# A change to a kernel

A Trainium2 kernel in raw Bass. Each change is traced through the code before it is run; then its result is given, and at the end why.

## The inputs

From the reference program:

~~~python
D_MODEL = 1024
BATCH = 1
SEQ = 128
DEPTH = 2
DEC_BATCH = 1
DEC_SEQ = 512
PAST_LEN = 128
GRID_W = 64
HEAD_DIM = 64
H_A = 6
NA_ROWS = 8
NA_COLS = 16
NA_QCOLS = 16
NA_KCOLS = 32
H_B = 4
DQK_B = 32
DV_B = 64
H_C = 6
KV_C = 2
MIX_WIDTH = H_A * HEAD_DIM + H_B * DV_B + H_C * HEAD_DIM
IN_SIZES = (H_A * HEAD_DIM, H_A * HEAD_DIM, H_A * HEAD_DIM,
            H_B * 2 * DQK_B, H_B * 2 * DQK_B, H_B * DV_B,
            H_C * HEAD_DIM, KV_C * HEAD_DIM, KV_C * HEAD_DIM)
IN_WIDTH = sum(IN_SIZES)
N_KEYS = 128
N_EXPERTS = N_KEYS * N_KEYS
PEER_HEADS = 8
PEER_TOPK = 16
PEER_DQ = 256
PEER_TOK_BLOCK = 128
Q_BLOCK = 128
ROPE_THETA = 10000.0
EPS = 1e-6
kernel_name = "hybrid_dit_prefix_natten_diff_gqa_peer"
_drawn_inputs = setup_inputs
def setup_inputs(seed: int = 0) -> dict:
    key = jax.random.key(seed)
    ks = jax.random.split(key, 24)
    f32 = jnp.float32
    def nrm(k, shape, s=1.0):
        return jax.random.normal(k, shape, f32) * s
    return {
        "x_prompt": nrm(ks[0], (BATCH, SEQ, D_MODEL)),
        "x_sample": nrm(ks[1], (DEC_BATCH, DEC_SEQ, D_MODEL)),
        "cache_a_k": nrm(ks[2], (DEC_BATCH, DEPTH, PAST_LEN, H_A, HEAD_DIM)),
        "cache_a_v": nrm(ks[3], (DEC_BATCH, DEPTH, PAST_LEN, H_A, HEAD_DIM)),
        "cache_b_k": nrm(ks[4], (DEC_BATCH, DEPTH, PAST_LEN, H_B, 2, DQK_B)),
        "cache_b_v": nrm(ks[5], (DEC_BATCH, DEPTH, PAST_LEN, H_B, DV_B)),
        "cache_c_k": nrm(ks[6], (DEC_BATCH, DEPTH, PAST_LEN, KV_C, HEAD_DIM)),
        "cache_c_v": nrm(ks[7], (DEC_BATCH, DEPTH, PAST_LEN, KV_C, HEAD_DIM)),
        "c": nrm(ks[8], (DEC_BATCH, D_MODEL)),
        "c_ctx": nrm(ks[9], (D_MODEL,)),
        "w_mod": nrm(ks[10], (DEPTH, D_MODEL, 6 * D_MODEL), 0.5 * D_MODEL ** -0.5),
        "b_mod": nrm(ks[11], (DEPTH, 6 * D_MODEL), 0.02),
        "norm_g": 1.0 + nrm(ks[12], (DEPTH, 2, D_MODEL), 0.1),
        "w_in": nrm(ks[13], (DEPTH, D_MODEL, IN_WIDTH), D_MODEL ** -0.5),
        "w_out": nrm(ks[14], (DEPTH, MIX_WIDTH, D_MODEL), MIX_WIDTH ** -0.5),
        "na_rpb": nrm(ks[15], (DEPTH, H_A, 2 * NA_ROWS - 1, 2 * NA_COLS - 1), 0.1),
        "diff_lambda": nrm(ks[16], (DEPTH, 4, DQK_B), 0.1),
        "diff_subln": 1.0 + nrm(ks[17], (DEPTH, DV_B), 0.1),
        "gqa_qk_norm": 1.0 + nrm(ks[18], (DEPTH, 2, HEAD_DIM), 0.1),
        "peer_wq": nrm(ks[19], (DEPTH, D_MODEL, PEER_HEADS * PEER_DQ), D_MODEL ** -0.5),
        "peer_keys": nrm(ks[20], (DEPTH, PEER_HEADS, 2, N_KEYS, PEER_DQ // 2), (PEER_DQ // 2) ** -0.5),
        "peer_u": nrm(ks[21], (DEPTH, N_EXPERTS, D_MODEL), D_MODEL ** -0.5),
        "peer_v": nrm(ks[22], (DEPTH, N_EXPERTS, D_MODEL), PEER_HEADS ** -0.5),
        "final_g": 1.0 + nrm(ks[23], (D_MODEL,), 0.1),
    }
def setup_inputs(seed=0):
    import zlib
    import numpy as np
    out = dict(_drawn_inputs(seed))
    spreads = {}
    factors = {'cache_a_k': 3.011,
     'cache_c_k': 6.179,
     'cache_c_v': 5.4,
     'na_rpb': 8.0,
     'diff_lambda': 6.379,
     'diff_subln': 2.975}
    for name, (base, spread) in spreads.items():
        noise = np.random.default_rng([zlib.crc32(name.encode()), seed]).standard_normal(out[name].shape)
        drawn = base * np.exp(spread * noise) if base else spread * noise
        out[name] = jnp.asarray(drawn.astype(out[name].dtype))
    for name, factor in factors.items():
        out[name] = (out[name] * factor).astype(out[name].dtype)
    return out
~~~

## The kernel

This version passes the check below. Parts that the changes do not touch are left out, as marked.

~~~python
import math
from contextlib import ExitStack
import numpy as np
import concourse.bass as bass
from concourse import mybir
F32 = mybir.dt.float32
U32 = mybir.dt.uint32
ALU = mybir.AluOpType
ACT = mybir.ActivationFunctionType
AX_X = mybir.AxisListType.X
P = 128
D = 1024
HP = P // 2
KC = D // P
L = 2
# ... lines 16 to 24 left out
NQK = 14
VW = 768
NV = VW // P
NWIN = NQK + NV
# ... lines 29 to 39 left out
NMOD = 48
MQ = 4
MW = KC * P // MQ
NCHUNK = NMOD // 8
# ... lines 44 to 52 left out
COLS = [("bmod", L * NMOD), ("gain", L * 2 * KC), ("fgain", KC), ("qkgain", L * 2), ("subln", L)]
def offsets(parts):
    out, at = {}, 0
    for name, n in parts:
# ... lines 57 to 62 left out
def attention_plan():
    maps, items, units = [], [], []
    for kind, chunks in (("A", 3), ("B", 2), ("C", 3)):
        for ch in range(chunks):
            for t in range(LT):
                for hh in range(2):
                    per = 2 if kind == "B" else 1
                    for c in range(per):
# ... lines 71 to 75 left out
                        else:
                            q, k, kp, kn, cc = CQ + ch, CK, 64 * hh, 64, 0
                        maps.append(dict(kind=kind, q=q, k=k, kp=kp, kn=kn, cc=cc, t=t, c=c,
                                         head=2 * ch + hh, item=len(items)))
                    vcol = {"A": 64 * (2 * ch + hh), "B": 384 + 64 * (2 * ch + hh), "C": 640 + 64 * hh}[kind]
                    items.append(dict(kind=kind, t=t, hh=hh, vcol=vcol, last=len(maps) - 1,
                                      first=len(maps) - per, unit=len(units)))
                units.append(dict(t=t, chunk={"A": 0, "B": 3, "C": 5}[kind] + ch, last=len(items) - 1))
    return maps, items, units
def span(m):
    return COL_SPAN[m["t"]][0:2] if m["kind"] == "A" else (0, NLAT)
def width(m):
    return span(m)[1] + NCTX
MAPS, ITEMS, UNITS = attention_plan()
NMAP, NITEM, NUNIT = len(MAPS), len(ITEMS), len(UNITS)
# ... lines 91 to 98 stand in the diff
ROOT_AT = BSUM_AT + 3
O_AT = 5 * 512 + 192
BY_LAST = {it["last"]: i for i, it in enumerate(ITEMS)}
UNIT_BY_LAST = {ITEMS[u["last"]]["last"]: i for i, u in enumerate(UNITS)}
def pair_items(k):
    return [BY_LAST[n] for n in (2 * k, 2 * k + 1) if n in BY_LAST] if 0 <= k < NPAIR else []
def turn_wide(i):
    return width(ITEMS[i]) == TOK
def turn_at(i):
    return 4 * 512 if ITEMS[i]["hh"] == 0 else 5 * 512 + 384 if turn_wide(i) else 6 * 512
def turn_place(i, b):
    return (b + 1) % NB if ITEMS[i]["hh"] and turn_wide(i) else b
def turn_order(items):
    inner = [(i, b) for i in items for b in range(min(width(ITEMS[i]) // P, NB - 1))]
    return inner, [(i, NB - 1) for i in items if turn_wide(i)]
def narrow(k):
    return width(MAPS[2 * k]) <= 512
def score_home(k, x):
    return 2 * x + (k % 2 if narrow(k) else 0)
def score_free(k):
    if k == 0 or (k == 1 and narrow(0) and narrow(1)):
        return None
    return k - 2 if narrow(k) and narrow(k - 1) else k - 1
def pair_unit(k):
    return UNIT_BY_LAST.get(2 * k + 1) if 0 <= k < NPAIR else None
def shares(n, places):
    return [(i + 1) * n // places - i * n // places for i in range(places)]
FRONT_BLOCKS = ([0] * 3 + [2] * 10 + [0] * 13 + [2] * 4 + [0] * 3 + [2] * 8 + [0])
FRONT = len(FRONT_BLOCKS)
PICKS = (24, 39)
# ... lines 129 to 147 stand in the diff
    at = {}
    if l + 1 < L:
        spots = [FRONT_FIRST + FRONT_GAP * n for n in range(FRONT)]
        spots += [SLOTS * (LT - 1) + PICK_FIRST + int(PICK_GAP * n) for n in range(PICKS[l + 1])]
    else:
        spots = [FRONT_FIRST + FRONT_GAP * n for n in range(3)]
    for g in spots:
        place = divmod(g + later, SLOTS)
        at[place] = at.get(place, 0) + 1
    return at
ROW_CALLS = [dict(P=[0] + [0] * 13 + [2] * 4 + [3] * 3, A=shares(68, NPAIR), O=[3, 2, 2, 2, 2, 2, 2, 3] + [2],
                  Q=shares(24, HC)),
             dict(P=[0] + shares(28, NWIN), A=shares(60, NPAIR), O=shares(12, KC) + [0], Q=shares(29, HC))]
assert all(sum(map(sum, x.values())) == SLOTS + 1 for x in ROW_CALLS)
def norm_calls(ni):
    l, half = divmod(ni, 2)
# ... lines 164 to 167 left out
def ctx_buffers(l):
    phase = [("A" if k < A_PAIRS else "B") if p == "A" else p for p in "PAOQ"
             for k, n in enumerate(ROW_CALLS[l][p]) for _ in range(n)]
    sets = {"P": (0, 1, 2, 7, 8), "A": (0, 1, 2, 3, 8), "B": (0, 1, 2, 3, 4, 5), "O": (0, 1, 2, 3, 4, 5),
            "Q": (0, 1, 2, 6, 7, 8)}
    buf, before, enters, last = [], [], [], {}
    for s in range(SLOTS):
        now = set.intersection(*(set(sets[phase[min(max(s + x, 0), SLOTS - 1)]]) for x in range(-6, CTX_LAG + 2)))
        b = min(sorted(now), key=lambda x: last.get(x, -1))
        buf.append(b)
        before.append(last.get(b))
        enters.append(phase[s] == "Q" and b > 5 and (b not in last or phase[last[b]] != "Q"))
        last[b] = s
    return buf, before, enters, phase
CTX_BUF = [ctx_buffers(l) for l in range(L)]
# ... lines 183 to 211 stand in the diff
            for step in front_blocks(l + 1):
                plan += step
    return {key: n for n, key in enumerate(plan)}
BLOCK = block_plan()
ORDER = list(BLOCK)
def ctx_uses():
    uses = []
    for l in range(L + 1):
        if l:
            uses += [("sum", l, h) for h in range(2)]
        uses.append(("sq", l, 0))
        if l == L:
            break
        uses += [("proj", l, 0), ("proj", l, 1), ("cn", l, 0)] + [("proj", l, g) for g in (2, 3, 4)]
        for kind, n in (("A", 2), ("B", 4), ("C", 2)):
# ... lines 227 to 231 left out
        uses += [("q", l, 0), ("q", l, 1), ("ks", l, 0), ("q", l, 2), ("ks", l, 1), ("q", l, 3), ("ks", l, 2),
                 ("ks", l, 3)]
# ... lines 234 to 241 left out
def build(nc, a):
    with ExitStack() as ctx:
        def sb(name, shape, dt=F32):
            return ctx.enter_context(nc.sbuf_tensor(name, shape, dt))
        def sem(name):
            return ctx.enter_context(nc.semaphore(name))
# ... lines 248 to 251 left out
        modT = sb("modT", [P, L, NMOD, 2])
# ... lines 253 to 262 left out
        def at(off, *shape):
            n = int(np.prod(shape))
            assert off + n <= WORK
# ... lines 266 to 298 left out
        assert KEYS + HC * P <= H_AT
# ... lines 300 to 308 left out
        assert o + 1920 + 2 * HEADS <= act_at
# ... lines 310 to 317 left out
        assert X_AT + 2 * D + 7 * P <= TAIL
        def front_space(h_, qk_, v_, prob_, probT_, o_, keys_, scores_):
            return dict(h=at(h_, KC, P), qk=at(qk_, NQK, P), v=at(v_, VW), prob=at(prob_, KC, P),
                        probT=at(probT_, 6, P), sd=at(probT_, 4 * P), o=at(o_, KC, P), keys=at(keys_, HC, P),
                        scores=at(scores_, HC, P), qT=at(prob_, 2, 4, P), cvar=at(prob_ + 4 * P, 4 * P),
                        bvar=at(h_, 3, 2 * P))
        spaces = [front_space(R_AT, R_AT + 1024, R_AT + 2816, R_AT + 3584, R_AT + 4608, O_AT_ + 3 * D, O_AT_,
                              O_AT_ + 2 * D)]
        spaces += [front_space(0, 8192, KEYS, 1024, KEYS + 768, TAIL, 2048, 4096) for _ in range(L)]
        picks = [pick_space(R_AT + 1024, R_AT + 5120, TAIL + 512)] + [lat_pick] * L
        KEYS_BEFORE = [None] + [LT * l - (l - 1) - 3 for l in range(1, L)]
        psum = ctx.enter_context(nc.psum_tensor("psum", [P, 8, 512], F32))
        flat = psum[:].rearrange("p b n -> p (b n)")
        pair = [psum[:, 2 * i:2 * i + 2, :].rearrange("p b n -> p (b n)") for i in range(3)]
        def mod_home(l, c):
# ... lines 333 to 339 stand in the diff
            return psum[:, 3 + p % 2, :]
        def con(name, p=P):
            return const[0:p, CO[name]:CO[name] + dict(CONSTS)[name]]
        iota4 = con("iota16").unsqueeze(1).unsqueeze(1).to_broadcast([P, 2, TOPK, TOPK])
        def tab(name):
            return table[:, TO[name]:TO[name] + 512]
        def col(name, i):
            return cols[:, FO[name] + i:FO[name] + i + 1]
        inputs_in = sem("inputs_in")
        residual_in = sem("residual_in")
        silu_exp = sem("silu_exp")
        c_ready = sem("c_ready")
        lam_sum = sem("lam_sum")
        lam_exp = sem("lam_exp")
        lam_ready = sem("lam_ready")
        mod_row = sem("mod_row")
        mod_turned = sem("mod_turned")
        mod_read = sem("mod_read")
# ... lines 358 to 433 left out
        def rd(*key):
            return ctx_read[USE[key] % 2], USE[key] // 2 + 1
        def cbank(*key):
            return psum[:, 6 + USE[key] % 2, :]
# ... lines 438 to 443 left out
        PROJ = NWIN + HC
# ... lines 445 to 447 left out
        def row_count(l, m):
            before = l * sum(x % NBUF == m % NBUF for x in range(SLOTS * LT))
# ... lines 450 to 452 left out
        def go(front, n):
            for _ in range(n):
                next(front)
        block = ctx.enter_context(nc.Block())
        @block.sync
        def _(sp):
# ... lines 459 to 462 left out
            def keys_and_values(l):
                C = spaces[l]
                sp.wait_ge(*rd("proj", l, 4))
# ... lines 466 to 473 left out
            weights = {"mod": a["w_mod"], "win": a["w_in"], "wout": a["w_out"], "wq": a["w_query"],
# ... lines 475 to 484 left out
            sp.dma_start(a["out_yT"][:, :, 0:NLAT], h).then_inc(y_stored, 16)
            sp.wait_ge(y_stored, 16 * 2)
            sp.wait_ge(kv_stored, 16 * 4 * L)
        @block.tensor
        def _(pe):
            def take(*key):
                n = BLOCK[key]
                pe.wait_ge(landed[n % RING], 16 * (n // RING + 1))
                return ring[:, n % RING]
            def release(last, *key):
                last.then_inc(freed[BLOCK[key] % RING], 1)
            def mod_tile(l, j):
                c, k = j // KC, j % KC
                w = take("mod", l, j).rearrange("p c m -> p (c m)")
# ... lines 499 to 505 stand in the diff
                release(last, "mod", l, j)
            def mod_turn(l, c):
                pe.wait_ge(mod_row, NCHUNK * l + c + 1)
                if NCHUNK * l + c:
                    pe.wait_ge(mod_read, NCHUNK * l + c)
                out = mod_home(l, c)[1]
                for i in range(KC):
                    last = pe.transpose(out[:, 2 * i:2 * i + 2], mrow[0:2, i * P:(i + 1) * P],
                                        const[0:2, CO["ident"]:CO["ident"] + 2])
                last.then_inc(mod_turned, 1)
            def square_sum(ni, c):
                pe.wait_ge(sq_ready, KC * ni + c + 1)
                pe.matmul(psum[:, 2, :], con("ones"), sq[:, c % 2, :], start=(c == 0),
                          stop=(c == KC - 1)).then_inc(sum_step, 1)
# ... lines 520 to 522 left out
            def opening():
                for c in range(KC):
                    square_sum(0, c)
                    for j in (2 * c, 2 * c + 1):
                        mod_tile(0, j)
                    if c == 5:
                        mod_turn(0, 0)
                mod_turn(0, 1)
            def post(l, p):
                what, ch = POST[p]
                if p >= 2:
                    pe.wait_ge(post_fin, POSTS * l + p - 1)
                if l == 0 and p == 1:
                    pe.wait_ge(mod_read, 4)
                if what == "norm":
                    pe.wait_ge(c_sq, 4 * l + ch + 1)
                    pe.matmul(psum[:, 2, :], con("pairsum"), sq[:, ch % 2, :], start=True,
                              stop=True).then_inc(post_mm, 1)
                else:
                    pe.wait_ge(proj_evac, PROJ * l + ch + 1)
# ... lines 543 to 549 stand in the diff
                    w = take("win", l, i)
                    out = psum[:, i % 2, :]
                    for k in range(KC):
                        if i == 0:
                            pe.wait_ge(h_done, KC * 2 * l + k + 1)
                        if i < NQK:
                            last = pe.matmul(out, w[:, k, :], h[:, k, :], start=(k == 0), stop=(k == KC - 1))
                        elif k % 2:
                            t = k // 2
                            for x in range(KC):
                                last = pe.matmul(out[:, t * P:(t + 1) * P], h[:, x, t * P:(t + 1) * P], w[:, x, :],
                                                 start=(x == 0), stop=(x == KC - 1))
                        if k == KC - 1:
                            release(last, "win", l, i)
# ... lines 564 to 577 stand in the diff
                for k in range(NPAIR + 2):
                    n = 2 * k
                    if k < NPAIR:
                        if score_free(k) is not None:
                            pe.wait_ge(exp_done, NMAP * l + 2 * score_free(k) + 2)
                        two = [(MAPS[n + x], score(k, x)) for x in range(2)]
                        last = [None, None]
                        for lat in range(2):
                            for x, (m, ps) in enumerate(two):
                                kp, kn, t = m["kp"], m["kn"], m["t"]
                                q = qk[kp:kp + kn, m["q"], t * P:(t + 1) * P]
                                at_, nk = span(m)
                                if lat == 0:
                                    pe.matmul(ps[:, 0:nk], q, qk[kp:kp + kn, m["k"], at_:at_ + nk], start=True, stop=True)
                                else:
# ... lines 593 to 597 left out
                    if u is not None:
# ... lines 599 to 610 left out
                                                 start=(b == 0), stop=(b == nb - 1))
                        last.then_inc(pv_done, 1)
                    turned = pair_items(k - 1)
                    if turned:
                        pe.wait_ge(share_set, NMAP * l + ITEMS[turned[-1]]["last"] + 1)
                    if turned and turned[0] > 0:
                        pe.wait_ge(pt_done, NITEM * l + turned[0])
                    inner, outer = turn_order(turned)
                    for i, b in inner + outer:
                        if (i, b) in outer[:1] and u is not None:
                            pe.wait_ge(o_evac, NUNIT * l + u + 1)
                        at_ = turn_at(i) + turn_place(i, b) * P
                        first, end = ITEMS[i]["first"], ITEMS[i]["last"]
                        for n in range(first, end + 1):
                            last = pe.matmul(flat[:, at_:at_ + P], prob[:, n % NPROB, b * P:(b + 1) * P],
# ... lines 626 to 635 stand in the diff
                        if b:
                            pe.wait_ge(bn_var, 2 * l + b)
                        pe.matmul(psum[:, 7, :], con("pairsum"), bsq[:, b, :], start=True, stop=True).then_inc(bn_mm, 1)
            def out_projection(l):
                pe.wait_ge(o_evac, NUNIT * (l + 1))
                pe.wait_ge(bn_fin, 2 * (l + 1))
                for c in range(KC):
                    if c >= 2:
                        pe.wait_ge(wout_added, KC * l + c - 1)
                    w = take("wout", l, c)
                    for k in range(KC):
                        last = pe.matmul(psum[:, c % 2, :], w[:, k, :], oT[:, k, :], start=(k == 0), stop=(k == KC - 1))
                    release(last, "wout", l, c)
                    if c >= 1:
                        square_sum(2 * l + 1, c - 1)
            def queries(l):
                for s in range(HC + 1):
                    if s < HC:
                        if s >= 2:
                            pe.wait_ge(proj_evac, PROJ * l + NWIN + s - 1)
                        w = take("wq", l, s)
                        for k in range(KC):
                            if s == 0:
                                pe.wait_ge(h_done, KC * (2 * l + 1) + k + 1)
                            last = pe.matmul(psum[:, s % 2, :], w[:, k, :], h[:, k, :], start=(k == 0), stop=(k == KC - 1))
                        release(last, "wq", l, s)
                    if s >= 1:
# ... lines 663 to 665 left out
                        pe.wait_ge(proj_evac, PROJ * l + NWIN + r + 1)
                        if r >= 2:
                            pe.wait_ge(scores_in, HC * l + r - 1)
                        for t in range(LT):
                            last = pe.matmul(psum[:, 2 + r % 2, t * P:(t + 1) * P], qTb[:, r % 2, t * P:(t + 1) * P],
# ... lines 671 to 683 left out
            def experts(l, front):
# ... lines 685 to 687 left out
                for t in range(LT):
# ... lines 689 to 691 left out
                    for s in range(SLOTS):
# ... lines 693 to 706 left out
                        go(front, places.get((t, s), 0))
# ... lines 708 to 739 left out
            def ctx_values(l, kind, chunks, vcol):
                out = begin("v" + kind, l, 0)
                pe.wait_ge(*rd("t" + kind, l, 0))
                pe.wait_ge(*rd("t" + kind, l, 1))
# ... lines 744 to 749 left out
            def ctx_keyscores(l, u):
                out = begin("ks", l, u)
                pe.wait_ge(*rd("q", l, u))
# ... lines 753 to 758 left out
            def ctx_front(l):
                if l:
                    pe.wait_ge(ctx_added, SLOTS * l)
                    for half in range(2):
                        out = begin("sum", l, half)
# ... lines 764 to 786 left out
                for g in range(5):
                    pe.wait_ge(*rd("proj", l, g))
# ... lines 789 to 822 left out
                for kind in "AC":
                    pe.wait_ge(*rd("v" + kind, l, 0))
# ... lines 825 to 850 left out
                for _ in range(PICKS[l]):
# ... lines 852 to 854 left out
            front = ctx_front(0)
            opening()
            for l in range(L):
                if l:
                    norm(2 * l)
                project(l, front)
                attention(l, front)
# ... lines 862 to 864 left out
                front = ctx_front(l + 1)
                experts(l, front)
            norm(2 * L)
        @block.scalar
        def _(act):
# ... lines 870 to 873 left out
            def mod_copy(l, c):
                act.wait_ge(*done("mod", l, KC * c + KC - 1))
                if NCHUNK * l + c:
                    act.wait_ge(mod_turned, NCHUNK * l + c)
                for x in range(MQ):
                    last = act.activation(mrow[0:2, MW * x:MW * x + MW],
                                          psum[32 * x:32 * x + 2, mod_home(l, c)[0], 0:MW], ACT.Copy)
                last.then_inc(mod_row, 1)
# ... lines 882 to 885 left out
            def norm(ni, slots):
# ... lines 887 to 890 left out
                for c in range(KC if ni % 2 == 0 else 0):
                    square(ni, c)
                    if ni == 0 and c == 5:
                        mod_copy(0, 0)
                root(*((ni // 2, 0) if ni % 2 == 0 else (ni // 2, 5)))
                if ni == 0:
                    mod_copy(0, 1)
# ... lines 898 to 907 left out
            def project(l, front, slots):
# ... lines 909 to 911 left out
                for i in range(NWIN):
                    if l == 0:
                        go(front, sum(FRONT_P[i][:-1]))
                    act.wait_ge(*done("win", l, i))
                    if i < NQK:
                        scale = B_SCALE if BQ <= i < BK else 0.125 if AQ <= i < AK else 1.0
                        act.activation(qk[:, i, :], psum[:, i % 2, :], ACT.Copy, scale=scale).then_inc(proj_evac, 1)
                    else:
                        m = i - NQK
                        act.activation(vN[:, :, m * P:(m + 1) * P], psum[:, i % 2, :].rearrange("p (t d) -> p t d", t=LT),
                                       ACT.Copy).then_inc(proj_evac, 1)
                    if i - 3 in NORM_AT:
                        r = NORM_AT.index(i - 3)
                        act.wait_ge(proj_evac, PROJ * l + r + 1)
                        if r >= 2:
                            act.wait_ge(post_mm, POSTS * l + NORM_AT[r - 2] + 1)
                        act.activation(sq[:, r % 2, :], qk[:, r, :], ACT.Square).then_inc(c_sq, 1)
# ... lines 929 to 935 stand in the diff
            def attention(l, front, slots):
                for k in range(NPAIR + 2):
                    u = pair_unit(k - 2)
                    for x in range(2):
                        if k < NPAIR:
                            n = 2 * k + x
                            w = width(MAPS[n])
                            act.wait_ge(max_done, NMAP * l + n + 1)
                            if n >= NPROB:
                                act.wait_ge(tr_done, NITEM * l + MAPS[n - NPROB]["item"] + 1)
                            act.activation(prob[:, n % NPROB, 0:w], score(k, x)[:, 0:w], ACT.Exp,
                                           bias=stat[:, 0, n % NPROB:n % NPROB + 1],
                                           accum_out=stat[:, 1, n % NPROB:n % NPROB + 1]).then_inc(exp_done, 1)
                        if x == 0 and u is not None:
                            act.wait_ge(pv_done, NUNIT * l + u + 1)
                            home = 7 + (UNITS[u]["chunk"] > 3)
                            if UNITS[u]["t"] == 0 and last_slot(l, (home,), "PA") is not None:
                                act.wait_ge(ctx_added, SLOTS * l + last_slot(l, (home,), "PA") + 1)
                            tok = slice(UNITS[u]["t"] * P, (UNITS[u]["t"] + 1) * P)
                            act.activation(oT[:, UNITS[u]["chunk"], tok], flat[:, O_AT:O_AT + P],
                                           ACT.Copy).then_inc(o_evac, 1)
                    for n in (2 * k, 2 * k + 1) if k < NPAIR else ():
                        act.wait_ge(inv_set, NMAP * l + n + 1)
                        if k >= 2:
                            act.wait_ge(tr_done, NITEM * l + MAPS[n - 4]["item"] + 1)
                        act.activation(shares_[:, n % 4, :], con("ident"), ACT.Copy,
                                       scale=stat[:, 2, n % NPROB:n % NPROB + 1]).then_inc(share_set, 1)
                    turned = pair_items(k - 1)
                    for i in turned:
                        it = ITEMS[i]
                        w = width(it)
                        act.wait_ge(tr_done, NITEM * l + (turned[-1] if turn_wide(i) else i) + 1)
                        if it["unit"] >= 2:
# ... lines 969 to 976 stand in the diff
                    if k == ROOT_AT:
                        act.wait_ge(bn_var, 2 * (l + 1))
                        act.activation(bsq, bsq, ACT.Sqrt).then_inc(bn_root, 1)
                    if k < NPAIR:
                        go(slots, ROW_CALLS[l]["A"][k])
            def out_projection(l, slots):
                for c in range(KC):
                    act.wait_ge(wout_added, KC * l + c + 1)
                    square(2 * l + 1, c)
                    go(slots, ROW_CALLS[l]["O"][c])
            def queries(l, slots):
                for s in range(HC + 1):
                    if s < HC:
                        act.wait_ge(*done("wq", l, s))
                        if s >= 2:
                            act.wait_ge(keyscore, HC * l + s - 1)
                        act.activation(qTb[:, s % 2, :], psum[:, s % 2, :], ACT.Copy).then_inc(proj_evac, 1)
                    if s >= 1:
                        r = s - 1
                        act.wait_ge(keyscore, HC * l + r + 1)
                        act.activation(scores[:, :, r, :], psum[:, 2 + r % 2, :].rearrange("p (t d) -> p t d", t=LT),
# ... lines 998 to 1008 left out
            def experts(l, front):
                places = front_places(l, ACT_LATER)
                softmax_exp(l, 0)
                for t in range(LT):
                    for s in range(0, SLOTS, 2):
# ... lines 1014 to 1030 left out
                        go(front, places.get((t, s), 0) + places.get((t, s + 1), 0))
# ... lines 1032 to 1046 left out
            def ctx_copy(out, key, scale=1.0, lo=0, n=None, last=True):
                n = int(np.prod(out.shape[1:])) if n is None else n
# ... lines 1049 to 1053 left out
                if last:
                    ins.then_inc(rd(*key)[0], 1)
            def ctx_exps(l, kind, i, n):
                C = spaces[l]
                act.wait_ge(*rd("s" + kind, l, i))
# ... lines 1059 to 1062 left out
            def ctx_sqrt(l, what, key, x):
                act.wait_ge(*rd(*key))
                act.activation(x, x, ACT.Sqrt).then_inc(ctx_sd, 1)
            def ctx_front(l):
                C = spaces[l]
                if l:
                    act.wait_ge(*rd("sum", l, 0))
                    act.wait_ge(*rd("sum", l, 1))
# ... lines 1071 to 1080 left out
                act.wait_ge(*rd("proj", l, 0))
# ... lines 1082 to 1119 left out
                act.wait_ge(*rd("vB", l, 0))
# ... lines 1121 to 1135 left out
                act.wait_ge(*rd("out", l, 0))
                act.wait_ge(*rd("out", l, 1))
# ... lines 1138 to 1155 left out
                for n in range(PICKS[l]):
                    if n == PICKS[l] - 5:
# ... lines 1158 to 1160 left out
            def ctx_key_copy(l, u):
                if l and u == 0:
                    act.wait_ge(expert_ready, (LT - 1) * (l - 1) + 2)
                ctx_copy(spaces[l]["scores"][:, 4 * u:4 * u + 4, :], ("ks", l, u))
            front = ctx_front(0)
            for l in range(L):
                slots = ctx_slots(l)
                norm(2 * l, slots)
                project(l, front, slots)
                attention(l, front, slots)
# ... lines 1171 to 1173 left out
                front = ctx_front(l + 1)
                experts(l, front)
            norm(2 * L, None)
        @block.vector
        def _(dve):
# ... lines 1179 to 1200 left out
            def mod_add(l, c):
                dve.wait_ge(mod_turned, NCHUNK * l + c + 1)
                out = modT[:, l, KC * c:KC * c + KC, :]
                b = cols[:, FO["bmod"] + NMOD * l + KC * c:FO["bmod"] + NMOD * l + KC * c + KC]
                dve.tensor_tensor(out, mod_home(l, c)[1].rearrange("p (i s) -> p i s", s=2),
                                  b.unsqueeze(2).to_broadcast([P, KC, 2]), ALU.add).then_inc(mod_read, 1)
                if c in (1, 4):
                    gcol = FO["gain"] + KC * (2 * l + c // 3)
                    dve.wait_ge(mod_read, NCHUNK * l + c + 1)
                    link(dve.scalar_tensor_tensor(out, out, 1.0, cols[:, gcol:gcol + KC].unsqueeze(2).to_broadcast(
                        [P, KC, 2]), ALU.add, ALU.mult))
# ... lines 1212 to 1216 left out
            def norm(ni, slots):
# ... lines 1218 to 1221 left out
                if ni == 0:
                    dve.tensor_scalar(var, psum[:, 2, :], 1.0 / D, EPS, ALU.mult, ALU.add).then_inc(var_ready, 1)
                    mod_add(0, 0)
                    dve.wait_ge(sd_ready, 1)
                    link(dve.reciprocal(rs, var))
                    mod_add(0, 1)
                else:
                    root(l, 5 if half else 0, psum[:, 2, :], D, slots, calls // 2)
                if ni == 2 * L:
                    for c in range(KC):
                        last = dve.scalar_tensor_tensor(h[:, c, :], xT[:, c, 0:NLAT], col("fgain", c), rs,
                                                        ALU.mult, ALU.mult)
                    last.then_inc(y_ready, 1)
                    return
                for c in range(KC):
                    dve.tensor_tensor(h[:, c, :], xT[:, c, 0:NLAT], rs, ALU.mult).then_inc(y_mult, 1)
            def project(l, front, slots):
                for i in range(NWIN):
                    if l == 0:
                        go(front, sum(FRONT_P[i][:-1]))
# ... lines 1242 to 1248 stand in the diff
            def posts(l, ps):
                for p in ps:
                    what, ch = POST[p]
                    dve.wait_ge(post_mm, POSTS * l + p + 1)
                    if what == "norm":
                        root(l, 1 + ch, psum[:, 2, :], 64)
                        dve.scalar_tensor_tensor(qk[:, ch, :], qk[:, ch, :], col("qkgain", 2 * l + (ch == 3)), rs,
                                                 ALU.mult, ALU.mult).then_inc(post_fin, 1)
                    else:
                        kind = "C" if ch < BQ else "B"
                        if p == 1:
                            dve.wait_ge(layer_in, 16 * 3 * (l + 1))
                        x = qk[:, ch, :]
                        dve.wait_ge(post_fin, POSTS * l + p)
                        dve.tensor_tensor(rot_out, post_out(p), tab("sin" + kind), ALU.mult)
# ... lines 1264 to 1269 stand in the diff
                        m = MAPS[n]
                        ps = score(k, n % 2)
                        dve.wait_ge(score_done, NMAP * l + n + 1)
                        if m["kind"] == "A":
                            nk, at_ = COL_SPAN[m["t"]][1:3]
                            b = bias[:, m["head"], at_:at_ + nk]
                            link(dve.tensor_tensor(ps[:, 0:nk], ps[:, 0:nk], b, ALU.add))
                        dve.tensor_reduce(stat[:, 0, n % NPROB:n % NPROB + 1], ps[:, 0:width(m)], AX_X,
                                          ALU.max, negate=True).then_inc(max_done, 1)
                    go(slots, min(ROW_CALLS[l]["A"][k], 1))
                    for n in (2 * k, 2 * k + 1):
                        m, s = MAPS[n], n % NPROB
                        dve.wait_ge(exp_done, NMAP * l + n + 1)
                        last = dve.reciprocal(stat[:, 2, s:s + 1], stat[:, 1, s:s + 1])
                        if m["kind"] == "B" and m["c"] == 1:
                            link(last)
                            last = dve.tensor_scalar(stat[:, 2, s:s + 1], stat[:, 2, s:s + 1], nlam[:, l:l + 1], None,
                                                     ALU.mult)
                        last.then_inc(inv_set, 1)
                    extras(l, k)
                    go(slots, max(ROW_CALLS[l]["A"][k] - 1, 0))
# ... lines 1291 to 1298 stand in the diff
                    dve.tensor_scalar(bsq[:, b, :], psum[:, 7, :], 1.0 / 64, EPS, ALU.mult, ALU.add).then_inc(bn_var, 1)
                if ROOT_AT < k <= ROOT_AT + 4:
                    i = k - ROOT_AT - 1
                    if i == 0:
                        dve.wait_ge(bn_root, l + 1)
                    b, half = i // 2, slice(256 * (i % 2), 256 * (i % 2) + 256)
                    link(dve.reciprocal(bsq[:, b, half], bsq[:, b, half]))
                    if i % 2:
                        dve.scalar_tensor_tensor(oT[:, 3 + b, :], oT[:, 3 + b, :], col("subln", l), bsq[:, b, :],
                                                 ALU.mult, ALU.mult).then_inc(bn_fin, 1)
            def out_projection(l, slots):
                for c in range(KC):
                    dve.wait_ge(*done("wout", l, c))
                    x = xT[:, c, 0:NLAT]
                    dve.scalar_tensor_tensor(x, psum[:, c % 2, :], modT[:, l, 2 * KC + c, 0:1], x, ALU.mult,
# ... lines 1314 to 1440 left out
            def slot_weights(S, out, ready, count):
                s2 = S["sel"].rearrange("p (h k) -> p h k", h=HEADS)
                g = S["gsum"][:, 0:HEADS]
                dve.wait_ge(ready, count)
# ... lines 1445 to 1448 left out
            def experts(l, front):
                done_ = [0]
                places = front_places(l, DVE_LATER)
                def dots(t, n):
                    for s in range(done_[0], min(done_[0] + n, SLOTS)):
# ... lines 1454 to 1461 left out
                        go(front, places.get((t, s), 0))
# ... lines 1463 to 1511 left out
            def ctx_add(l, key, col_of, first):
# ... lines 1513 to 1517 left out
                last.then_inc(rd(*key)[0], 1)
            def ctx_var(out, key, n, w):
                dve.wait_ge(*mm(*key))
                dve.tensor_scalar(out, cbank(*key)[:, 0:w], 1.0 / n, EPS, ALU.mult, ALU.add).then_inc(rd(*key)[0], 1)
# ... lines 1522 to 1536 left out
            def ctx_top(l, kind, i, n):
# ... lines 1538 to 1542 left out
                dve.tensor_tensor(C["prob"][:, n * i:n * i + n, :], ps, best.unsqueeze(2).to_broadcast([P, n, P]),
                                  ALU.subtract).then_inc(rd(*key)[0], 1)
# ... lines 1545 to 1559 left out
            def ctx_front(l):
                C = spaces[l]
                if l:
                    for half in range(2):
                        ctx_add(l - 1, ("sum", l, half), 5 * KC, 4 * half)
# ... lines 1565 to 1624 left out
                for n in range(10):
                    if l == 0 and n in (5, 7, 9):
# ... lines 1627 to 1629 left out
                        dve.wait_ge(*rd("ks", 0, u))
# ... lines 1631 to 1633 left out
                if l == 0:
                    dve.wait_ge(*rd("ks", 0, 3))
                    yield from search(picks[0], C["scores"], 12, 4)
                else:
                    dve.wait_ge(kv_stored, 16 * 4 * (l + 1))
                    for u in range(4):
                        dve.wait_ge(*rd("ks", l, u))
# ... lines 1641 to 1645 left out
            front = ctx_front(0)
            for l in range(L):
                slots = ctx_slots(l)
                norm(2 * l, slots)
                project(l, front, slots)
                attention(l, front, slots)
# ... lines 1652 to 1654 left out
                front = ctx_front(l + 1)
                experts(l, front)
            norm(2 * L, None)
        @block.gpsimd
        def _(pool):
            ctx_next = [0]
            def ctx_gather(l, calls):
                buf, before, enters, _ = CTX_BUF[l]
                while ctx_next[0] < SLOTS:
                    s = ctx_next[0]
                    b = buf[s]
                    if s > calls + NBUF - 1 or (before[s] is not None and before[s] > calls - CTX_LAG - 1):
# ... lines 1667 to 1671 left out
                    if before[s] is not None:
# ... lines 1673 to 1680 left out
            def gather(l):
                pool.wait_ge(keyscore, HC * (l + 1))
                for t in range(LT):
                    if t > 0:
                        pool.wait_ge(expert_ready, (LT - 1) * l + t)
                    for s in range(SLOTS):
# ... lines 1687 to 1689 left out
                        if m < NBUF and last_slot(l, (ROW_HOME[m],)) is not None:
# ... lines 1691 to 1697 left out
            for l in range(L):
# ... lines 1699 to 1717 left out
                for i in range(NWIN):
# ... lines 1719 to 1721 left out
                for k in range(NPAIR):
# ... lines 1723 to 1734 left out
                assert ctx_next[0] == SLOTS
# ... lines 1736 to 1744 left out
def constants():
# ... lines 1746 to 1772 left out
    cat = lambda parts, src: np.concatenate([src[n] for n, _ in parts], 1).astype(np.float32)
# ... lines 1774 to 1781 left out
def kernel(x_prompt, x_sample, cache_a_k, cache_a_v, cache_b_k, cache_b_v, cache_c_k, cache_c_v, c, c_ctx,
# ... lines 1783 to 1796 left out
    ins["w_mod"] = w_mod.reshape(L, KC, P, NCHUNK, KC * P).transpose(0, 3, 1, 2, 4).reshape(L, NMOD, P, KC, P)
# ... lines 1798 to 1820 left out
    for name, v_ in ins.items():
        arrays[name + "_dram"] = np.ascontiguousarray(v_)
        args[name] = nc.dram_tensor(name + "_dram", v_.shape, F32, kind="ExternalInput").ap()
    for name, shape in outs.items():
# ... lines 1825 to 1834 left out
~~~

## The check

Each version is built for the chip and then run in the instruction-level simulator with its race detector on. The run must end, and the outputs must be finite and agree with the reference within bounds. A version can fail by a data race, a semaphore race, a deadlock, NaN or inf, wrong values, a read of memory that it has not written, or a refusal by the build. The simulator fills memory that was never written with NaN and refuses most reads of bytes that still belong to an earlier tile. The race detector takes semaphore waits and drains, with what follows from them, as order. Queue order serves between TensorE's matmuls and transposes, except in the row-tile case below; on another engine it does not order a compute instruction's write after an earlier compute instruction's read, whatever the distance. It also counts as data races, when nothing orders them, two engines on one PSUM bank and 32-partition quadrant, reads included; two matmuls from different row tiles of one tiling mode into one bank and quadrant; and two Pool instructions in which different Q7 cores both read or both write the same 16 partitions, the cores being counted from each operand's start partition. A wait on an engine's compute instruction covers its earlier compute instructions. Most reads of SBUF or PSUM bytes last written under another tensor's name are refused, padding included.

## Change 1, to the kernel above

~~~diff
--- before.py
+++ after.py
@@ -91,8 +91,6 @@
 NPAIR = NMAP // 2
 A_PAIRS = sum(m["kind"] == "A" for m in MAPS) // 2
 A_MAPS = 2 * A_PAIRS
-MOD_PAIR = 2
-MOD_CYCLE = 5
 GELU_C = math.sqrt(2.0 / math.pi)
 GELU_S = math.sqrt(0.044715) / GELU_C
 BSUM_AT = 33
@@ -129,19 +127,23 @@
 PARTS = (1, 3, 5, 7)
 FRONT_SEQ = [("fm", "fm", "fm", "mfmfmfmfmfmfmf"), ("fm", "", "", "mfmfmf"), ("fm", "fm", "fm", "mfmf"),
              ("fm", "fm", "fm", "mfmf"), ("f", "fm", "f", "mfmfmf"), ("m", "m", "fm", "mfffffff"), ("f", "", "", "fff")]
-FRONT_SEQ += [("f",) * 4] * (PICKS[0] // 4)
+FRONT_SEQ += [("fn",) * 4] * (PICKS[0] // 4)
+FRONT_SEQ += [("n",) * 4] * (12 - PICKS[0] // 4)
 FRONT_SEQ += [("",) * 4] * (NWIN - len(FRONT_SEQ))
 FRONT_P = [[x.count("f") for x in parts] for parts in FRONT_SEQ]
 assert sum(map(sum, FRONT_P)) == FRONT + PICKS[0]
 assert sum(x.count("m") for parts in FRONT_SEQ for x in parts) == 32
-def chunk_place(n):
-    left = 8 * (n - 1)
+def chunk_place(kind, n):
+    left = 8 * n
     for i, parts in enumerate(FRONT_SEQ):
-        left -= sum(x.count("m") for x in parts)
+        left -= sum(x.count(kind) for x in parts)
         if left <= 0:
             return i
-CHUNK_COPY = {chunk_place(c) + 1: c for c in range(2, 6)}
-CHUNK_TURN = {chunk_place(c) + 2: c for c in range(2, 6)}
+CHUNK_DONE = {chunk_place("m", c - 1): (0, c) for c in range(2, NCHUNK)}
+CHUNK_DONE.update({chunk_place("n", c + 1): (1, c) for c in range(NCHUNK)})
+CHUNK_COPY = {i + 1: x for i, x in CHUNK_DONE.items()}
+CHUNK_TURN = {i + 2: x for i, x in CHUNK_DONE.items()}
+assert len(CHUNK_DONE) == 2 * NCHUNK - 2
 FRONT_FIRST, FRONT_GAP, PICK_FIRST, PICK_GAP = 12, 8, 10, 2.5
 DVE_LATER, ACT_LATER = 4, 6
 def front_places(l, later):
@@ -183,29 +185,21 @@
 def last_slot(l, bufs, phases="PABOQ"):
     buf, _, _, phase = CTX_BUF[l]
     return max((s for s in range(SLOTS) if buf[s] in bufs and phase[s] in phases), default=None)
-def pair_mods(l, k):
-    c, r = divmod(k - MOD_PAIR, MOD_CYCLE)
-    if l + 1 == L or k < MOD_PAIR or c >= NCHUNK or r > 2:
-        return []
-    return [(l + 1, 8 * c + j) for j in range(3 * r, min(3 * r + 3, 8))]
-def pair_chunk(l, k, r):
-    c, x = divmod(k - MOD_PAIR, MOD_CYCLE)
-    return c if l + 1 < L and k >= MOD_PAIR and c < NCHUNK and x == r else None
 def front_blocks(l):
     blocks = [("cwin", l, i) for i in range(NWIN)] + [("cwout", l, i) for i in range(KC)]
     blocks = iter(blocks + [("cwq", l, i) for i in range(HC)])
     return [[next(blocks) for _ in range(n)] for n in FRONT_BLOCKS] + [[]] * PICKS[l]
+def mod_order():
+    return {"m": iter([(0, j) for j in range(16, NMOD)]), "n": iter([(1, j) for j in range(NMOD)])}
 def block_plan():
     plan = [("mod", 0, j) for j in range(16)]
     for l in range(L):
-        front, mods = iter(front_blocks(l)), iter(range(16, NMOD))
+        front, mods = iter(front_blocks(l)), mod_order()
         for i in range(NWIN):
             plan.append(("win", l, i))
             for seq in FRONT_SEQ[i] if l == 0 else ():
                 for x in seq:
-                    plan += next(front) if x == "f" else [("mod", 0, next(mods))]
-        for k in range(NPAIR + 2):
-            plan += [("mod", m, j) for m, j in pair_mods(l, k)]
+                    plan += next(front) if x == "f" else [("mod", *next(mods[x]))]
         plan += [("wout", l, i) for i in range(KC)]
         plan += [("wq", l, i) for i in range(HC)]
         if l + 1 < L:
@@ -333,7 +327,7 @@
             if l == 0:
                 bank = (3, 4, 5, 4, 3, 5)[c]
                 return bank, psum[:, 5, 0:16] if c < 2 else psum[:, bank, 256:272]
-            return 7, psum[:, 7, 256:272]
+            return 6 + c % 2, psum[:, 6 + c % 2, 256:272]
         def score(k, x):
             return flat[:, 512 * score_home(k, x):512 * score_home(k, x) + TOK]
         def post_out(p):
@@ -499,7 +493,10 @@
                 if k == 0 and l == 0 and c >= 2:
                     pe.wait_ge(mod_read, 3 if c == 5 else 2)
                 elif k == 0 and l:
-                    pe.wait_ge(mod_read, NCHUNK * l + c)
+                    pe.wait_ge(*rd("ks", 0, 3))
+                    pe.wait_ge(*rd("ks", 0, 2))
+                    if c >= 2:
+                        pe.wait_ge(mod_read, NCHUNK * l + c - 1)
                 for x in range(MQ):
                     last = pe.matmul(psum[32 * x:32 * x + 2, mod_home(l, c)[0], 0:MW], cT[:, k, :],
                                      w[:, MW * x:MW * x + MW], start=(k == 0), stop=(k == KC - 1))
@@ -543,7 +540,7 @@
                     rot = con("rotC" if ch < BQ else "rotB")
                     pe.matmul(post_out(p), rot, qk[:, ch, :], start=True, stop=True).then_inc(post_mm, 1)
             def project(l, front):
-                mods = iter(range(16, NMOD))
+                mods = mod_order()
                 for i in range(NWIN):
                     if i >= 2:
                         pe.wait_ge(proj_evac, PROJ * l + i - 1)
@@ -564,14 +561,17 @@
                             if 4 <= i < 4 + POSTS:
                                 post(l, i - 4)
                             if l == 0 and i in CHUNK_TURN:
-                                mod_turn(0, CHUNK_TURN[i])
+                                mod_turn(*CHUNK_TURN[i])
                         if l == 0 and k in PARTS:
                             for x in FRONT_SEQ[i][PARTS.index(k)]:
                                 if x == "f":
                                     go(front, 1)
                                 else:
-                                    mod_tile(0, next(mods))
+                                    mod_tile(*next(mods[x]))
             def attention(l, front):
+                if l == 0:
+                    mod_turn(*CHUNK_TURN[NWIN])
+                    pe.wait_ge(mod_read, 2 * NCHUNK)
                 pe.wait_ge(proj_evac, PROJ * l + NWIN)
                 pe.wait_ge(post_fin, POSTS * (l + 1))
                 pe.wait_ge(layer_in, 16 * 3 * (l + 1))
@@ -626,10 +626,6 @@
                                              shares_[:, n % 4, :], start=(n == first), stop=(n == end))
                         if b == width(ITEMS[i]) // P - 1:
                             last.then_inc(tr_done, 1)
-                    for m, j in pair_mods(l, k):
-                        mod_tile(m, j)
-                    if pair_chunk(l, k, 4) is not None:
-                        mod_turn(l + 1, pair_chunk(l, k, 4))
                     if BSUM_AT <= k < BSUM_AT + 2:
                         b = k - BSUM_AT
                         pe.wait_ge(b_sq, 2 * l + b + 1)
@@ -929,7 +925,7 @@
                     if i - 5 in NORM_AT:
                         root(l, 1 + NORM_AT.index(i - 5))
                     if l == 0 and i in CHUNK_COPY:
-                        mod_copy(0, CHUNK_COPY[i])
+                        mod_copy(*CHUNK_COPY[i])
                     if l == 0:
                         go(front, FRONT_P[i][-1])
                     go(slots, ROW_CALLS[l]["P"][i + 1])
@@ -969,8 +965,6 @@
                             act.wait_ge(pv_done, NUNIT * l + it["unit"] - 1)
                         act.activation(probT[:, it["unit"] % 2, it["hh"], 0:w], flat[:, turn_at(i):turn_at(i) + w],
                                        ACT.Copy).then_inc(pt_done, 1)
-                    if pair_chunk(l, k, 3) is not None:
-                        mod_copy(l + 1, pair_chunk(l, k, 3))
                     if k in (BSUM_AT - 2, BSUM_AT - 1):
                         b = k - BSUM_AT + 2
                         act.activation(bsq[:, b, :], oT[:, 3 + b, :], ACT.Square).then_inc(b_sq, 1)
@@ -1242,7 +1236,7 @@
                     if i >= 5:
                         posts(l, (i - 5,) if i < 17 else ())
                     if l == 0 and i in CHUNK_TURN:
-                        mod_add(0, CHUNK_TURN[i])
+                        mod_add(*CHUNK_TURN[i])
                     if l == 0:
                         go(front, FRONT_P[i][-1])
                     go(slots, ROW_CALLS[l]["P"][i + 1])
@@ -1264,6 +1258,8 @@
                         link(dve.tensor_tensor(x, x, tab("cos" + kind), ALU.mult))
                         dve.tensor_tensor(x, x, rot_out, ALU.add).then_inc(post_fin, 1)
             def attention(l, front, slots):
+                if l == 0:
+                    mod_add(*CHUNK_TURN[NWIN])
                 dve.wait_ge(bias_ready, 6 * (l + 1))
                 for k in range(NPAIR):
                     for n in (2 * k, 2 * k + 1):
@@ -1291,8 +1287,6 @@
                 for k in (NPAIR, NPAIR + 1):
                     extras(l, k)
             def extras(l, k):
-                if pair_chunk(l, k, 4) is not None:
-                    mod_add(l + 1, pair_chunk(l, k, 4))
                 if BSUM_AT < k <= BSUM_AT + 2:
                     b = k - BSUM_AT - 1
                     dve.wait_ge(bn_mm, 2 * l + b + 1)
~~~

### Trace

1. Hunks in order.
- Constants: `MOD_PAIR` and `MOD_CYCLE` go.
- `FRONT_SEQ` gains "n" marks; `chunk_place` takes a kind; `CHUNK_DONE`, `CHUNK_COPY` and `CHUNK_TURN` now hold (layer, chunk).
- `pair_mods` and `pair_chunk` go; `mod_order` arrives and `block_plan` reorders the ring blocks.
- `mod_home` for layer 1 moves from bank 7 to `6 + c % 2`.
- `mod_tile` for layer 1 waits on two `rd("ks", 0, ..)` counts and `mod_read`.
- PE `project` and `attention`, ACT `project` and `attention`, and DVE `project`, `attention` and `extras` move the layer 1 modulation from attention 0 into projection 0. Semaphores touched: `mod_row`, `mod_turned`, `mod_read`, `ctx_read`, ring `landed` and `freed`. Buffers: `mrow`, `modT`, PSUM banks 6 and 7.

2. Do the schedule counts agree? The "f" counts of entries 0 to 6 are 10, 4, 5, 5, 6, 8, 4, total 42. `FRONT_BLOCKS` has 3+10+13+4+3+8+1 = 42. Entries 7 to 12 add 4 each, 24 = `PICKS[0]`, so the sum assertion holds. The "m" counts are 10, 4, 5, 5, 4, 4, 0, total 32. The "n" marks are 6 entries of 4 plus 12 − 6 = 6 more entries of 4, 48 = `NMOD`. Entries used are 7+6+6 = 19 and `NWIN` is 14+6 = 20, so entry 19 is empty. All assertions hold.

3. Where do chunks finish? For "m", `chunk_place("m", c - 1)` with c = 2, 3, 4, 5 asks for 8, 16, 24, 32 marks against running totals 10, 14, 19, 24, 28, 32: places 0, 2, 3, 5, the former ones. For "n", 8(c+1) marks at 4 per entry from 7 give places 8, 10, 12, 14, 16, 18. All ten keys differ, so the dictionary assertion holds. Copies for layer 1 fall at 9, 11, 13, 15, 17, 19 and turns at 10, 12, 14, 16, 18, 20. Key 20 is `NWIN`, outside every projection loop; `mod_turn(*CHUNK_TURN[NWIN])` on PE and `mod_add(*CHUNK_TURN[NWIN])` on DVE pick it up. No chunk is lost.

4. Does the load order match the take order? `block_plan` appends `("win", 0, i)` and then the marks of each part string; PE takes "win" and then walks the same strings at k = 1, 3, 5, 7 with its own `mod_order()`. At entry 7 each part is an empty front list followed by `("mod", 1, j)`, j = 0 to 3; on PE `go(front, 1)` and then `mod_tile(1, j)`. The last "n" is (1, 47) at entry 18. Orders agree. "win" i stays held while three mods are taken at k = 1, 3, 5; each is released before the next take. The ring depth is left out, but entry 0 already holds its "win" across more interleaved blocks before k = 7. The SP loop that walks `ORDER` is left out.

5. Are banks 6 and 7 free when `mod_tile(1, 0)` starts at i = 7, k = 1? Context work uses `cbank`, bank `6 + USE % 2`. The layer 0 list ends with ("q", 3), ("ks", 2), ("ks", 3), so the last two uses sit in opposite banks. The new `pe.wait_ge(*rd("ks", 0, 3))` and `rd("ks", 0, 2)` cover the readers of both. The 42 front steps end at entry 6, and what follows is the pick steps of the search on `C["scores"]`, an SBUF copy. The next context use is ("sum", 1, 0) in `experts(0, ..)`. The banks are free.

6. Can that wait hang? PE blocks at i = 7, k = 1, before releasing "win" 7. The increment comes from `ctx_key_copy` on ACT. ACT runs front steps up to 42 at the end of its i = 6, and steps 43 to 45 before its wait for "win" 7; both need PE only up to its i = 6. On DVE, the `range(10)` steps wait for ks at n = 5, 7, 9, then for ks 3 before the last search, so the copies belong to the end of the 42 steps. The exact ACT lines (1138-1155) are left out; the printed placement allows no cycle.

7. Can a layer 1 chunk overwrite one still in use in its bank? Chunk 2 returns to bank 6 at i = 11, with `pe.wait_ge(mod_read, NCHUNK * l + c - 1)` = 7, meaning chunk (1,0) was added. PE turned it at i = 10, DVE adds it at its own i = 10, whose post (p = 5) was issued by PE at i = 9. For chunk 5 at i = 17 the wait is 10, chunk (1,3), turned at 16. The `mod_read` increment sits on the very `tensor_tensor` that reads the bank. Chunks 0 and 1 need no such wait, since layer 0 homes are banks 3, 4 and 5. The suspicion is answered.

8. Copy, turn and add within one chunk. ACT `mod_copy(1, 0)` at i = 9 waits for the release of mod (1, 7) and `mod_turned` 6; chunk (0,5) was turned at i = 7, so `mrow` is free. `mod_turn(1, 0)` at i = 10 waits `mod_row` 7 and `mod_read` 6, and so follows ACT's read of bank 6 before writing columns 256:272 there. DVE waits `mod_turned` 7. Meanwhile PE fills bank 7 with chunk 1. Two engines never share a bank unordered. The Trainium skill's PSUM page makes bank and quadrant the unit for collisions, and here whole banks alternate.

9. Accumulation flags. The four tiles of `mod_tile` write partitions 32x to 32x+1, four quadrants, each opened with `start=(k == 0)`. By the PSUM page a first matmul clears the whole bank on its quadrants, so an interleaved start in the same bank could lose a sum. The interleaved groups are "win" in banks 0 and 1, posts in 2 to 4, the turn of chunk (0,5) at i = 7 in bank 5, and layer 1 turns in the other of 6 and 7: turn c comes at place c+1's entry, while chunk c+1 is in the opposite bank. At i = 10 the turn of chunk 0 is in bank 6 and the tiles 12 to 15 belong to chunk 1, bank 7. No partial sum is cleared.

10. Tail in attention 0. PE issues `mod_turn(1, 5)`: it needs `mod_row` 12, produced by ACT at i = 19, and `mod_read` 11, chunk 4 added by DVE at i = 18. PE then waits `mod_read` 12; DVE's first attention act is `mod_add(1, 5)`, needing only `mod_turned` 12. No engine waits backwards. That PE wait also precedes any attention matmul into banks 6 and 7 (`turn_at` uses 6 * 512, the B sums use bank 7).

11. Removed blocks and earlier writes. `pair_mods` and `pair_chunk` have no remaining printed use. `modT` has an L axis, so writing its layer 1 half earlier touches nothing of layer 0. `mrow` and `cT` were already live in attention as well as early projection; their allocation lines are left out. `mod_add` keeps its own `mod_read` wait before the scale for c = 1 and 4, and calling it between front steps keeps the `link` counts in issue order.

12. Weighing. No fault emerges. The riskiest access is the first layer 1 mod matmul into bank 6 or 7 while context score copies may still read there; the two `rd("ks", 0, ..)` waits close it, with `mod_read` 2·NCHUNK closing the other end. What remains open is the omitted ACT and SP code, where a hang would be the form of failure. The forecast is a pass.

Verdict before the run: it passes the check (chance of passing: 86 in 100).

### Result

The version passed the check. It also gave the right result on a Trainium2 chip.

## Why change 1 passed

A near version deadlocked:

~~~text
DeadlockException: Deadlock detected!
simulate(): machine quiescent with 53 timeline(s) still parked — deadlock:
  core 0 I-11400: parked on SemWait { wait: SyncWait { sync_type: semaphore, id: 184, ant_name: Some("freed3"), wait_mode: sem_ge_imm, wait_value: Some(25), wait_reg: None }, receive_overhead_ns: 8 }
  core 0 I-1578: parked on SemWait { wait: SyncWait { sync_type: semaphore, id: 109, ant_name: Some("mod_read"), wait_mode: sem_ge_imm, wait_value: Some(6), wait_reg: None }, receive_overhead_ns: 29 }
[cut]
~~~

From that version to this one:

~~~diff
--- before.py
+++ after.py
@@ -496,5 +496,6 @@
                     pe.wait_ge(*rd("ks", 0, 3))
                     pe.wait_ge(*rd("ks", 0, 2))
-                    pe.wait_ge(mod_read, NCHUNK * l + max(c - 1, 0))
+                    if c >= 2:
+                        pe.wait_ge(mod_read, NCHUNK * l + c - 1)
                 for x in range(MQ):
                     last = pe.matmul(psum[32 * x:32 * x + 2, mod_home(l, c)[0], 0:MW], cT[:, k, :],
~~~

The easiest place to break is the wait before the first tile of a layer 1 chunk. `mod_home` puts those chunks in banks 6 and 7. Layer 0 chunks use banks 3, 4 and 5, so chunks (1,0) and (1,1) have no earlier chunk to wait for. The two `rd("ks", 0, ..)` waits cover the context readers of banks 6 and 7. From chunk 2 on, `if c >= 2:` waits for `NCHUNK * l + c - 1`, the add of the chunk two before, already turned.

The near version had `max(c - 1, 0)`, which makes chunk (1,0) wait for `mod_read` 6. That sixth increment is the add of (0,5). Chunk (0,5) finishes at entry 5, so its `mod_turn` comes at i = 7 with k = `KC - 1`. The first tile of (1,0) comes at i = 7, k = 1, earlier on the same TensorE queue. TensorE waits for an add that needs its own later transpose.

The message matches: one instruction is parked on `mod_read` with value 6. The wait on `freed3` is likely behind it; the message names no engine. The deciding rule comes from the code: a queue cannot wait on what it issues later.

The trace in hindsight. The forecast was right. Step 7 decided it: "Chunks 0 and 1 need no such wait, since layer 0 homes are banks 3, 4 and 5", with 7 for chunk 2 and 10 for chunk 5, both recounting correctly.

Step 4 is false where it says entry 0 holds its "win" "across more interleaved blocks before k = 7". The first three `FRONT_BLOCKS` are 0, so entry 0 interleaves three mod blocks there, the same three as entry 7.

Steps 4, 6 and 12 left the SP loop and the ACT lines of `ctx_front` open; the pass settles that they hide no hang in this run. The trace did not note that a wait on `mod_read` 6 at i = 7 would have hung.

To carry over. When work is moved earlier on an in-order queue, check for each wait whether the counted increment depends on an instruction that same queue issues later, especially for the first chunks, and whether the new bank needs that wait at all.
